# A change to a kernel

A Trainium2 kernel in Tile. Each change is traced through the code before it is run; then its result is given, and at the end why.

## The reference

~~~python
import math
import jax, jax.numpy as jnp
from jax import lax
import numpy as np
D_MODEL = 1024
BATCH = 1
SEQ = 512
DEPTH = 1
PLE_DIM = 256
CHUNK = 128
A_GROUPS = 8
A_GROUP_DIM = D_MODEL // A_GROUPS
A_WIDTH = A_GROUPS * A_GROUP_DIM
B_HEADS = 8
B_QK_DIM = 64
B_V_DIM = 2 * B_QK_DIM
B_QK_WIDTH = B_HEADS * 2 * B_QK_DIM
B_WIDTH = B_HEADS * B_V_DIM
Q_BLOCK = 128
ROPE_THETA = 10000.0
LN_EPS = 1e-5
RMS_EPS = 1e-5
DEEPNORM_ALPHA = (2 * DEPTH) ** 0.25
DEEPNORM_BETA = (8 * DEPTH) ** -0.25
IN_SIZES = (A_WIDTH, A_WIDTH, A_WIDTH, B_QK_WIDTH, B_QK_WIDTH, B_WIDTH, B_WIDTH, D_MODEL, D_MODEL)
IN_WIDTH = sum(IN_SIZES)
IN_OFFSETS = tuple(int(o) for o in np.cumsum(IN_SIZES)[:-1])
B_V_OFFSET = 3 * A_WIDTH + 2 * B_QK_WIDTH
kernel_name = "hybrid_gmlp_diffattn_gated_deepnorm"
def layer_norm(x, g, b):
    xf = x.astype(jnp.float32)
    mu = jnp.mean(xf, axis=-1, keepdims=True)
    xc = xf - mu
    var = jnp.mean(xc * xc, axis=-1, keepdims=True)
    y = xc * lax.rsqrt(var + LN_EPS) * g.astype(jnp.float32) + b.astype(jnp.float32)
    return y.astype(x.dtype)
def rms_norm(x, g):
    xf = x.astype(jnp.float32)
    y = xf * lax.rsqrt(jnp.mean(xf * xf, axis=-1, keepdims=True) + RMS_EPS) * g.astype(jnp.float32)
    return y.astype(x.dtype)
def rope_tables(positions, dim):
    inv_freq = ROPE_THETA ** (-jnp.arange(0, dim, 2, dtype=jnp.float32) / dim)
    ang = positions.astype(jnp.float32)[..., None] * inv_freq
    return jnp.cos(ang), jnp.sin(ang)
def apply_rope(t, cos, sin):
    c = cos[:, :, None, None, :].astype(t.dtype)
    s = sin[:, :, None, None, :].astype(t.dtype)
    t1, t2 = jnp.split(t, 2, axis=-1)
    return jnp.concatenate([t1 * c - t2 * s, t2 * c + t1 * s], axis=-1)
def diff_attention(q, k, v, lam):
    bn, s_len = q.shape[0], q.shape[1]
    nb = s_len // Q_BLOCK
    qb = q.reshape(bn, nb, Q_BLOCK, B_HEADS, 2, B_QK_DIM).transpose(1, 0, 2, 3, 4, 5)
    starts = jnp.arange(nb, dtype=jnp.int32) * Q_BLOCK
    kpos = jnp.arange(s_len, dtype=jnp.int32)
    def block(args):
        qblk, start = args
        qpos = start + jnp.arange(Q_BLOCK, dtype=jnp.int32)
        mask = kpos[None, :] <= qpos[:, None]
        sc = jnp.einsum("bqhmd,bkhmd->bhmqk", qblk, k,
                        preferred_element_type=jnp.float32)
        sc = jnp.where(mask, sc, -jnp.inf)
        pr = jax.nn.softmax(sc, axis=-1)
        a = pr[:, :, 0] - lam * pr[:, :, 1]
        return jnp.einsum("bhqk,bkhd->bqhd", a.astype(v.dtype), v)
    o = lax.map(block, (qb, starts))
    return o.transpose(1, 0, 2, 3, 4).reshape(bn, s_len, B_HEADS, B_V_DIM)
def setup_inputs(seed: int = 0) -> dict:
    key = jax.random.key(seed)
    ks = jax.random.split(key, 24)
    f32 = jnp.float32
    nrm = lambda k, shape, scale: jax.random.normal(k, shape, f32) * scale
    x = nrm(ks[0], (BATCH, SEQ, D_MODEL), 1.0)
    p = nrm(ks[1], (DEPTH, BATCH, SEQ, PLE_DIM), 1.0)
    offset = jax.random.randint(ks[2], (BATCH, 1), 0, 1024, dtype=jnp.int32)
    positions = offset + jnp.arange(SEQ, dtype=jnp.int32)[None, :]
    w_in = nrm(ks[3], (DEPTH, D_MODEL, IN_WIDTH), D_MODEL ** -0.5)
    w_in = w_in.at[:, :, B_V_OFFSET:B_V_OFFSET + B_WIDTH].multiply(DEEPNORM_BETA)
    a_ln_g = 1.0 + nrm(ks[4], (DEPTH, A_WIDTH), 0.05)
    a_ln_b = nrm(ks[5], (DEPTH, A_WIDTH), 0.02)
    a_w_s = nrm(ks[6], (DEPTH, A_GROUPS, CHUNK, CHUNK), CHUNK ** -0.5)
    a_b_s = 1.0 + nrm(ks[7], (DEPTH, A_GROUPS, CHUNK), 0.1)
    b_lam_q1 = nrm(ks[8], (DEPTH, B_QK_DIM), 0.1)
    b_lam_k1 = nrm(ks[9], (DEPTH, B_QK_DIM), 0.1)
    b_lam_q2 = nrm(ks[10], (DEPTH, B_QK_DIM), 0.1)
    b_lam_k2 = nrm(ks[11], (DEPTH, B_QK_DIM), 0.1)
    b_subln_g = 1.0 + nrm(ks[12], (DEPTH, B_V_DIM), 0.05)
    w_branch_a = nrm(ks[13], (DEPTH, A_WIDTH, D_MODEL), A_WIDTH ** -0.5 * DEEPNORM_BETA)
    w_branch_b = nrm(ks[14], (DEPTH, B_WIDTH, D_MODEL), B_WIDTH ** -0.5 * DEEPNORM_BETA)
    w_out = nrm(ks[15], (DEPTH, D_MODEL, D_MODEL), D_MODEL ** -0.5 * DEEPNORM_BETA)
    w_ple = nrm(ks[16], (DEPTH, PLE_DIM, D_MODEL), PLE_DIM ** -0.5 * DEEPNORM_BETA)
    w_ple_gate = nrm(ks[17], (DEPTH, D_MODEL, D_MODEL), D_MODEL ** -0.5)
    ln_g = 1.0 + nrm(ks[18], (DEPTH, D_MODEL), 0.05)
    ln_b = nrm(ks[19], (DEPTH, D_MODEL), 0.02)
    return {"x": x, "p": p, "positions": positions, "w_in": w_in,
            "a_ln_g": a_ln_g, "a_ln_b": a_ln_b, "a_w_s": a_w_s, "a_b_s": a_b_s,
            "b_lam_q1": b_lam_q1, "b_lam_k1": b_lam_k1, "b_lam_q2": b_lam_q2, "b_lam_k2": b_lam_k2,
            "b_subln_g": b_subln_g, "w_branch_a": w_branch_a, "w_branch_b": w_branch_b,
            "w_out": w_out, "w_ple": w_ple, "w_ple_gate": w_ple_gate,
            "ln_g": ln_g, "ln_b": ln_b}
def reference(x, p, positions, w_in, a_ln_g, a_ln_b, a_w_s, a_b_s,
              b_lam_q1, b_lam_k1, b_lam_q2, b_lam_k2, b_subln_g,
              w_branch_a, w_branch_b, w_out, w_ple, w_ple_gate, ln_g, ln_b):
    bn, s_len, _ = x.shape
    n_chunks = s_len // CHUNK
    cos, sin = rope_tables(positions, B_QK_DIM)
    causal_chunk = jnp.tril(jnp.ones((CHUNK, CHUNK), dtype=bool))
    for i in range(DEPTH):
        lam_init = 0.8 - 0.6 * math.exp(-0.3 * i)
        h = x @ w_in[i]
        ua, va, za, qh, kh, vh, zb, ga, gb = jnp.split(h, IN_OFFSETS, axis=-1)
        ua = jax.nn.gelu(ua, approximate=False)
        va = layer_norm(jax.nn.gelu(va, approximate=False), a_ln_g[i], a_ln_b[i])
        vc = va.reshape(bn, n_chunks, CHUNK, A_GROUPS, A_GROUP_DIM)
        ws = jnp.where(causal_chunk, a_w_s[i], 0.0)
        sa = jnp.einsum("gts,bnsgc->bntgc", ws, vc) + a_b_s[i].T[:, :, None]
        ya = ua * sa.reshape(bn, s_len, A_WIDTH) * jax.nn.silu(za)
        q = apply_rope(qh.reshape(bn, s_len, B_HEADS, 2, B_QK_DIM), cos, sin) * (B_QK_DIM ** -0.5)
        k = apply_rope(kh.reshape(bn, s_len, B_HEADS, 2, B_QK_DIM), cos, sin)
        lam = (jnp.exp(jnp.sum(b_lam_q1[i].astype(jnp.float32) * b_lam_k1[i].astype(jnp.float32)))
               - jnp.exp(jnp.sum(b_lam_q2[i].astype(jnp.float32) * b_lam_k2[i].astype(jnp.float32)))
               + lam_init)
        o = diff_attention(q, k, vh.reshape(bn, s_len, B_HEADS, B_V_DIM), lam)
        o = rms_norm(o, b_subln_g[i]) * (1.0 - lam_init)
        yb = o.reshape(bn, s_len, B_WIDTH) * jax.nn.silu(zb)
        merged = jax.nn.sigmoid(ga) * (ya @ w_branch_a[i]) + jax.nn.sigmoid(gb) * (yb @ w_branch_b[i])
        mix_out = merged @ w_out[i]
        ple = jax.nn.sigmoid(x @ w_ple_gate[i]) * (p[i] @ w_ple[i])
        x = layer_norm(DEEPNORM_ALPHA * x + mix_out + ple, ln_g[i], ln_b[i])
    return x
_drawn_inputs = setup_inputs
def setup_inputs(seed=0):
    import zlib
    import numpy as np
    out = dict(_drawn_inputs(seed))
    spreads = {}
    factors = {'a_ln_g': 36.242,
     'a_ln_b': 64.0,
     'a_b_s': 8.0,
     'b_lam_q1': 7.441,
     'b_lam_k1': 24.402,
     'b_lam_q2': 38.399,
     'b_lam_k2': 12.436,
     'b_subln_g': 21.502,
     'ln_b': 2.847}
    for name, (base, spread) in spreads.items():
        noise = np.random.default_rng([zlib.crc32(name.encode()), seed]).standard_normal(out[name].shape)
        drawn = base * np.exp(spread * noise) if base else spread * noise
        out[name] = __import__('jax').numpy.asarray(drawn.astype(out[name].dtype))
    for name, factor in factors.items():
        out[name] = (out[name] * factor).astype(out[name].dtype)
    return out
~~~

## The kernel

This version passes the check below. Parts that the changes do not touch are left out, as marked.

~~~python
import heapq
import math
from contextlib import ExitStack
import numpy as np
import concourse.bass as bass
import concourse.tile as tile
from concourse import mybir
from concourse._compat import with_exitstack
from concourse.masks import make_identity
F32 = mybir.dt.float32
F32R = mybir.dt.float32r
BF16 = mybir.dt.bfloat16
I32 = mybir.dt.int32
AF = mybir.ActivationFunctionType
OP = mybir.AluOpType
AX = mybir.AxisListType
P = 128
D = 1024
T = 512
KT = D // P
NT = T // P
NH = 8
DK = 64
HALF = DK // 2
PLE = 256
ALPHA = 2.0 ** 0.25
LAM_INIT = 0.2
EPS = 1e-5
BIG = 1e30
WARM = 9
GATE = 3
HIGH = (2,)
LOW = (12,)
ROPE = (2, 6, 8, 14, 18, 24)
EARLY = 1
BEGIN = 14
STRETCH = 1.0
PERIOD = (13, 16, 20, 23)
COMBINE = (10, 10, 13, 11)
TURN = (23, 24, 32, 27)
VALUES = (34, 36, 41, 41)
TAIL = (2, 14, 26, 44)
SPLITS = ((4, 7), (13, 16))
SPATIAL = (160, 22)
def two_pi_parts():
    rest, parts = 2.0 * math.pi, []
    for bits in (5, 1, 7, 7):
        e = math.floor(math.log2(rest)) - bits + 1
        q = math.floor(rest / 2.0 ** e) * 2.0 ** e
        parts.append(q)
        rest -= q
    parts.append(float(np.float32(rest)))
    return parts
def feature_units(off, n):
    return [("f", [off + g * P + c for c in range(P)]) for g in range(n)]
def rope_units(off, pair):
    out = []
    for a in range(2):
        cols = []
        for hd in range(2):
            for m in range(2):
                base = off + (2 * pair + hd) * P + m * DK + a * HALF
                cols += list(range(base, base + HALF))
        out.append(("f", cols))
    return out
def token_units(off):
    return [("t", off + c * T, kk) for c in range(2) for kk in range(4)]
UA, VA, ZA, QO, KO, VO, ZB, GA, GB = (i * D for i in range(9))
QUARTERS = {"11": (0, 1), "21": (2, 3), "12": (4, 5), "22": (6, 7)}
CHAINS = (("a", "11"), ("c", "21"), ("a", "12"), ("b", "22"), ("a", "22"), ("b", "12"), ("a", "21"))
def plan():
    units, steps = [], []
    def add(name, w, us):
        for u in us:
            steps.append((name, len(units), "", None))
            units.append((w, u))
    def quad(name, w, us):
        first, last = len(units), {}
        units.extend((w, u) for u in us)
        for chain, quarter in CHAINS:
            for j in range(2):
                steps.append((name, first + QUARTERS[quarter][j], chain, last.get((chain, j))))
                last[chain, j] = len(steps) - 1
    v = token_units(VO)
    for kk in range(4):
        add("v", "in", (v[kk], v[4 + kk]))
    for p in range(4):
        add("k", "in", rope_units(KO, p))
        add("q", "in", rope_units(QO, p))
        add("zb", "in", feature_units(ZB + 2 * p * P, 2))
        if p == 0:
            add("ua", "in", feature_units(UA, EARLY))
    add("ua", "in", feature_units(UA + EARLY * P, KT - EARLY))
    add("za", "in", feature_units(ZA, 8))
    quad("va", "in", token_units(VA))
    quad("ga", "in", token_units(GA))
    quad("gb", "in", token_units(GB))
    quad("pg", "pg", token_units(0))
    add("ple", "ple", [("p", 0), ("p", 1)])
    add("wa", "a", token_units(0))
    add("wb", "b", token_units(0))
    add("out", "out", token_units(0))
    return units, steps
UNITS, STEPS = plan()
FOLLOWS = {step[3]: i for i, step in enumerate(STEPS) if step[3] is not None}
def pack(ws):
    out = np.empty((len(UNITS), P, 1024), np.float32)
    for i, (w, u) in enumerate(UNITS):
        a = ws[w]
        if u[0] == "f":
            cols = u[1]
            if cols[-1] - cols[0] == P - 1:
                s = a[:, cols[0]:cols[0] + P]
            else:
                s = a[:, cols]
            out[i] = s.reshape(KT, P, P).transpose(1, 0, 2).reshape(P, 1024)
        elif u[0] == "t":
            _, c, kk = u
            s = a[2 * kk * P:(2 * kk + 2) * P, c:c + T]
            out[i] = s.reshape(2, P, T).transpose(1, 0, 2).reshape(P, 1024)
        else:
            s = a[:, u[1] * T:(u[1] + 1) * T]
            out[i] = s.reshape(2, P, T).transpose(1, 0, 2).reshape(P, 1024)
    return out
def bcast(ap, n, parts=P):
    return bass.AP(tensor=ap.tensor, offset=ap.offset, ap=[[0, parts], [1, n]])
@with_exitstack
def hybrid_layer(ctx: ExitStack, tc: tile.TileContext, a, out: bass.AP):
    nc = tc.nc
    pe, dve, act, pool, sp = nc.tensor, nc.vector, nc.scalar, nc.gpsimd, nc.sync
    ctx.enter_context(tc.manual_schedule())
    consts = ctx.enter_context(tc.tile_pool(name="consts", bufs=1))
    wraw = ctx.enter_context(tc.tile_pool(name="wraw", bufs=3))
    wsp = ctx.enter_context(tc.tile_pool(name="wsp", bufs=4))
    big = ctx.enter_context(tc.tile_pool(name="big", bufs=1))
    psum = ctx.enter_context(tc.tile_pool(name="psum", bufs=1, space=bass.MemoryType.PSUM))
    dram = ctx.enter_context(tc.tile_pool(name="dram", bufs=1, space=bass.MemoryType.DRAM))
    def pbank(tag, bufs):
        return psum.tile([P, T], F32, tag=tag, name=f"ps_{tag}", bufs=bufs)
    def pp():
        return pbank("pp", 3)
    def main_banks():
        return [pp(), pp(), pp(), pbank("tx", 1)]
    def other_banks():
        return [pbank("sc", 2), pbank("sc", 2), pbank("tr", 1), pbank("po", 1)]
    clock = [0, 0]
    agenda = []
    def later(n, fn, *args):
        clock[1] += 1
        heapq.heappush(agenda, (clock[0] + n, clock[1], fn, args))
    def product(ps, s, m, start, stop, read_within=False):
        pe.matmul(ps, s, m, start=start, stop=stop, skip_group_check=read_within)
        clock[0] += 1
        while agenda and agenda[0][0] <= clock[0]:
            _, _, fn, args = heapq.heappop(agenda)
            fn(*args)
    def flush():
        while agenda:
            _, _, fn, args = heapq.heappop(agenda)
            fn(*args)
    def three(ps, s_h, s_l, m_h, m_l, first, last, read_within=False):
        product(ps, s_h, m_h, first, False, read_within)
        product(ps, s_h, m_l, False, False, read_within)
        product(ps, s_l, m_h, False, last, read_within)
    W = a["w"]
    raw, split = {}, {}
    cursor = [0]
    def cut(h, l, x):
        act.activation(h, x, AF.Copy)
        dve.tensor_tensor(out=l, in0=x, in1=h.bitcast(F32), op=OP.subtract)
    sums = []
    def load(u, pieces=1):
        if u >= len(STEPS) or u in raw or STEPS[u][3] is not None:
            return
        _, unit, chain, _ = STEPS[u]
        if chain == "a":
            if not sums:
                return
            r = sums[0].tile([P, 1024], F32, name="wa", tag="wa", bufs=3)
        else:
            r = wraw.tile([P, 1024], F32, name="wr", tag="wr")
        n = 1024 // pieces
        raw[u] = r
        for j in range(pieces):
            sp.dma_start(out=r[:, j * n:(j + 1) * n], in_=W[unit][:, j * n:(j + 1) * n])
            yield
    def follow(u):
        if u in FOLLOWS:
            raw[FOLLOWS[u]] = raw[u]
            pool.dma_start(out=raw[u], in_=W[STEPS[FOLLOWS[u]][1]], accum_op=OP.add)
    def parts_of(u):
        h = wsp.tile([P, 1024], F32R, name="wh", tag="wh")
        l = wsp.tile([P, 1024], F32R, name="wl", tag="wl")
        split[u] = (h, l)
        return h, l
    def prep(u, pieces=1):
        if u < len(STEPS) and u not in split:
            run(load(u))
            h, l = parts_of(u)
            n = 1024 // pieces
            for j in range(pieces):
                s = slice(j * n, (j + 1) * n)
                cut(h[:, s], l[:, s], raw[u][:, s])
                yield
            follow(u)
    def spread(u, high=HIGH[0], low=LOW[0]):
        if u >= len(STEPS) or u in split:
            return
        h, l = parts_of(u)
        def high_part():
            act.activation(h, raw[u], AF.Copy)
        def low_part():
            dve.tensor_tensor(out=l, in0=raw[u], in1=h.bitcast(F32), op=OP.subtract)
            follow(u)
        later(high, high_part)
        later(low, low_part)
    def next_unit(name):
        u = cursor[0]
        assert STEPS[u][0] == name, (STEPS[u][0], name)
        cursor[0] += 1
        for g in (prep(u), prep(u + 1), prep(u + 2), load(u + 3), load(u + 4), load(u + 5)):
            run(g)
        spread(u + 3)
        return split.pop(u)
    def next_pair(name):
        u = cursor[0]
# ... lines 227 to 232 left out
        def ask(at, v, chains):
            if v < len(STEPS) and STEPS[v][2] in chains:
                later(at, lambda: run(load(v)))
# ... lines 236 to 243 left out
    def run(gen):
        for _ in gen:
            pass
    def feature_group(ps, name, mh, ml):
        h, l = next_unit(name)
        for k in range(KT):
            s = slice(k * P, (k + 1) * P)
            three(ps, h[:, s], l[:, s], mh[:, k, :], ml[:, k, :], k == 0, k == KT - 1)
    def token_chunk(banks, name, sh, sl):
        for k in range(KT):
            if k % 2 == 0:
                h, l = next_unit(name)
            m = slice((k % 2) * T, (k % 2 + 1) * T)
            for t in range(NT):
                ts = slice(t * P, (t + 1) * P)
                three(banks[t], sh[:, k, ts], sl[:, k, ts], h[:, m], l[:, m], k == 0, k == KT - 1)
    zeros = big.tile([P, T], BF16, name="zeros", tag="Y")
# ... lines 261 to 264 left out
    xh = big.tile([P, KT, T], F32R, name="xh", tag="X0")
    xl = big.tile([P, KT, T], F32R, name="xl", tag="X1")
    xr = big.tile([P, KT, T], F32, name="xr", tag="U")
# ... lines 268 to 270 left out
        sp.dma_start(out=xr[:, k, :], in_=a["xT"][k * P:(k + 1) * P, :])
# ... lines 272 to 281 left out
    ident = consts.tile([P, P], F32, name="ident")
    make_identity(nc, ident)
    mask = consts.tile([P, T], F32, name="mask")
# ... lines 285 to 287 left out
    mhalf = consts.tile([P, 8], F32, name="mhalf")
    pool.memset(mhalf, -0.5)
    halfpi = consts.tile([P, 1], F32, name="halfpi")
    pool.memset(halfpi, math.pi / 2)
    cs = consts.tile([P, T], F32, name="cs")
    sn = consts.tile([P, T], F32, name="sn")
    invf = consts.tile([P, 1], F32, name="invf")
    g08 = consts.tile([P, 1], F32, name="g08")
    lamv = consts.tile([P, 4, DK], F32, name="lamv")
    def load_constants():
        sp.dma_start(out=sn.bitcast(I32), in_=bcast(a["pos"], T))
        sp.dma_start(out=invf, in_=a["invf"])
        sp.dma_start(out=g08, in_=a["subln_g"].rearrange("a p -> p a"))
        for i, n in enumerate(("q1", "k1", "q2", "k2")):
            sp.dma_start(out=lamv[:, i, :], in_=bcast(a["lam_" + n], DK))
    yb = big.tile([P, NH, T], F32, name="yb", tag="Y")
    attn = ExitStack()
    ap_ = attn.enter_context(tc.tile_pool(name="attn", bufs=1))
    v = ap_.tile([P, NT, D], F32, name="v")
    def small(shape, name, bufs=6):
        return consts.tile(shape, F32, name=name, tag=name, bufs=bufs)
    def rope_tables():
        ang = ap_.tile([P, T], F32, name="ang", tag="m", bufs=6)
        n = ap_.tile([P, T], F32, name="nn", tag="m", bufs=6)
        magic = 1.5 * 2.0 ** 23
        near = float(np.float32(2 * math.pi))
        def angles():
            dve.tensor_copy(ang, sn.bitcast(I32))
            dve.tensor_scalar(out=ang, in0=ang, scalar1=invf[:, 0:1], scalar2=None, op0=OP.mult)
        def reduce(parts):
            dve.tensor_scalar(out=n, in0=ang, scalar1=1.0 / (2 * math.pi), scalar2=magic,
                              op0=OP.mult, op1=OP.add)
            dve.tensor_scalar(out=n, in0=n, scalar1=magic, scalar2=None, op0=OP.subtract)
            for c in parts:
                dve.scalar_tensor_tensor(out=ang, in0=n, scalar=-c, in1=ang, op0=OP.mult, op1=OP.add)
        def sines():
            pi32 = float(np.float32(math.pi))
            dve.tensor_scalar(out=ang, in0=ang, scalar1=pi32, scalar2=-pi32, op0=OP.min, op1=OP.max)
            dve.scalar_tensor_tensor(out=n, in0=ang, scalar=-1.0, in1=ang, op0=OP.mult, op1=OP.max)
            act.activation(sn, ang, AF.Sin)
            act.activation(cs, n, AF.Sin, bias=halfpi[:, 0:1], scale=-1.0)
# ... lines 329 to 333 left out
    neglam = consts.tile([P, 1], F32, name="neglam")
    def lam():
        d = small([P, 2], "lamd", 1)
        e = small([P, 2], "lame", 1)
        junk = small([P, DK], "junk", 1)
        for i in range(2):
            dve.tensor_tensor(out=junk, in0=lamv[:, 2 * i, :], in1=lamv[:, 2 * i + 1, :], op=OP.mult)
            dve.tensor_reduce(out=d[:, i:i + 1], in_=junk, axis=AX.X, op=OP.add)
        act.activation(e, d, AF.Exp)
        dve.tensor_tensor(out=neglam, in0=e[:, 1:2], in1=e[:, 0:1], op=OP.subtract)
        dve.tensor_scalar(out=neglam, in0=neglam, scalar1=-LAM_INIT, scalar2=None, op0=OP.add)
        dve.tensor_scalar(out=g08, in0=g08, scalar1=1.0 - LAM_INIT, scalar2=None, op0=OP.mult)
    def values_of_x():
        def out_of(c, t, bank):
            act.activation(v[:, t, c * T:(c + 1) * T], bank, AF.Copy)
        banks = (main_banks(), other_banks())
# ... lines 350 to 360 left out
    xsd = dram.tile([2, 8, P, T], F32, name="xsd")
    def quarter(k, t):
        return xr[:, k:k + 2, t * 2 * P:(t + 1) * 2 * P]
    def sums_of_x():
        made = {}
        def piece(kp, j):
# ... lines 367 to 370 left out
            m = ap_.tile([P, 2, 2 * P], F32, name="p0", tag="p0", bufs=3)
            h = ap_.tile([P, 2, 2 * P], F32R, name="p1", tag="p1", bufs=3)
            l = ap_.tile([P, 2, 2 * P], F32R, name="at", tag="at", bufs=2)
            made[j] = m
            dve.tensor_tensor(out=m, in0=x, in1=y, op=op)
            def store(i, part):
                act.dma_start(out=xsd[i, 2 * j + kp], in_=part.rearrange("p a b -> p (a b)").bitcast(F32))
            def high():
                act.activation(h, m, AF.Copy)
                store(0, h)
            def low():
                dve.tensor_tensor(out=l, in0=m, in1=h.bitcast(F32), op=OP.subtract)
                later(5, store, 1, l)
# ... lines 384 to 388 left out
    def rope(name, p):
        A, B = pp(), pp()
        m, parts = [], []
        def turn(bank, table):
            m.append(ap_.tile([P, T], F32, name="m", tag="m", bufs=6))
            dve.tensor_tensor(out=m[-1], in0=bank, in1=table, op=OP.mult)
        def join():
            pool.tensor_tensor(out=m[0], in0=m[0], in1=m[3], op=OP.subtract)
            pool.tensor_tensor(out=m[2], in0=m[2], in1=m[1], op=OP.add)
        def high():
            for j in range(2):
                h = ap_.tile([P, T], F32R, name=f"h{j}", tag=f"h{j}")
                act.activation(h, m[2 * j], AF.Copy)
                parts.append(h)
        def low():
            for j in range(2):
                l = ap_.tile([P, T], F32R, name=f"l{j}", tag=f"l{j}")
                pool.tensor_tensor(out=l, in0=m[2 * j], in1=parts[j].bitcast(F32), op=OP.subtract)
                parts.append(l)
        def stack():
            for hd in range(2):
                s = ap_.tile([P, 2, T], F32R, name=name, tag=name, bufs=3)
# ... lines 411 to 420 left out
        def swap(h):
            s = ap_.tile([P, 2, T], F32R, name="kx", tag="kx", bufs=3)
            stacks["kx", h] = s
            k = stacks["k", h]
            for b in range(2):
                sp.dma_start(out=s[b * DK:(b + 1) * DK, :, :].bitcast(F32),
                             in_=k[(1 - b) * DK:(2 - b) * DK, :, :].bitcast(F32))
# ... lines 428 to 437 left out
    def gate_b(p):
        banks = [pp(), pp()]
        for bank in banks:
            feature_group(bank, "zb", xh, xl)
        def out_of():
            for i, bank in enumerate(banks):
                act.activation(yb[:, 2 * p + i, :], bank, AF.Silu)
        later(GATE, out_of)
    def attention(p, begin, stretch=1.0):
        todo = {}
        def scores(h, i):
            n = (i + 1) * P
            N = max(n, 2 * P)
# ... lines 451 to 456 left out
            pr = [ap_.tile([P, T], F32, name=f"p{m}", tag=f"p{m}", bufs=3) for m in range(2)]
# ... lines 458 to 468 left out
        def combine(h, i):
# ... lines 470 to 476 left out
            dve.tensor_scalar(out=rho, in0=r1, scalar1=st[:, 2:3], scalar2=neglam[:, 0:1],
                              op0=OP.mult, op1=OP.mult)
            dve.reciprocal(out=todo["r0", h][:, i:i + 1], in_=st[:, 2:3])
            dve.scalar_tensor_tensor(out=pr[0][:, :n], in0=pr[1][:, :n], scalar=rho[:, 0:1],
                                     in1=pr[0][:, :n], op0=OP.mult, op1=OP.add)
            todo[h, i] = pr[0]
        def transposes(h, i):
            n = (i + 1) * P
            ad = todo[h, i]
            tr = pbank("tr", 1)
            for j in range(i + 1):
                pe.transpose(tr[:, j * P:(j + 1) * P], ad[:, j * P:(j + 1) * P], ident)
            at = ap_.tile([P, T], F32, name="at", tag="at", bufs=2)
            act.activation(at[:, :n], tr[:, :n], AF.Copy)
            todo[h, i] = at
        def values(h, i):
            at = todo.pop((h, i))
            if i == 0:
                todo["po", h] = pbank("po", 1)
            po = todo["po", h]
            for j in range(i + 1):
                pe.matmul(po[:, i * P:(i + 1) * P], at[:, j * P:(j + 1) * P],
                          v[:, j, h * P:(h + 1) * P], start=j == 0, stop=j == i)
        def squares(h):
            po = todo.pop(("po", h))
            r0 = todo.pop(("r0", h))
            on = ap_.tile([P, NT, P], F32, name="on", tag="on")
            dve.tensor_tensor(out=on, in0=po.rearrange("p (i d) -> p i d", i=NT),
                              in1=r0[:, :, None].to_broadcast([P, NT, P]), op=OP.mult)
            dve.tensor_scalar(out=on, in0=on, scalar1=2.0 ** 64, scalar2=-2.0 ** 64, op0=OP.min, op1=OP.max)
            sq = ap_.tile([P, NT, P], F32, name="sq", tag="at", bufs=2)
            act.activation(sq, on, AF.Square, scale=2.0 ** -8)
            todo["sq", h] = on, sq
        def norm(h):
# ... lines 511 to 514 left out
            dve.tensor_reduce(out=ss, in_=sq, axis=AX.X, op=OP.add)
            dve.tensor_scalar(out=ok, in0=ss, scalar1=2.0 ** 112, scalar2=None, op0=OP.is_lt)
            dve.tensor_scalar(out=ss, in0=ss, scalar1=2.0 ** 112, scalar2=2.0 ** 16 / P,
                              op0=OP.min, op1=OP.mult)
            dve.tensor_scalar(out=ss, in0=ss, scalar1=EPS, scalar2=None, op0=OP.add)
            pool.tensor_tensor(out=f, in0=ss, in1=mhalf[:, :NT], op=OP.pow)
            pool.tensor_tensor(out=f, in0=f, in1=ok, op=OP.mult)
            todo["f", h] = f
        def scale(h):
            on, _ = todo["sq", h]
            f = todo.pop(("f", h))
            pool.tensor_tensor(out=on, in0=on, in1=f[:, :, None].to_broadcast([P, NT, P]), op=OP.mult)
        def turned(h):
            on, _ = todo.pop(("sq", h))
            tr = pbank("tx" if h < NH - 1 else "tr", 1)
            for i in range(NT):
                pe.transpose(tr[:, i * P:(i + 1) * P], on[:, i, :], ident)
            act.activation(on, tr.rearrange("p (i d) -> p i d", i=NT), AF.Copy, scale=g08[:, 0:1])
            z = yb[:, h, :].rearrange("p (i d) -> p i d", i=NT)
            pool.tensor_tensor(out=z, in0=z, in1=on, op=OP.mult)
        at = begin
        for hd in range(2):
# ... lines 537 to 551 left out
    ua = big.tile([P, KT, T], F32, name="ua", tag="U")
    def ua_out(g, bank):
        act.activation(ua[:, g, :], bank, AF.Copy)
    def ua_groups(groups):
        for g in groups:
            bank = pp()
            feature_group(bank, "ua", xh, xl)
            later(2, ua_out, g, bank)
# ... lines 560 to 567 left out
    attention(3, BEGIN, STRETCH)
    ua_groups(range(EARLY, KT))
    def ua_gelu(g):
        act.activation(ua[:, g, :], ua[:, g, :], AF.Gelu)
    def za_groups(groups, tile_of):
        def gate_a(g, bank):
            sz = tile_of()
            act.activation(sz, bank, AF.Silu)
            def times():
                dve.tensor_tensor(out=ua[:, g, :], in0=ua[:, g, :], in1=sz, op=OP.mult)
            later(4, times)
        for g in groups:
            bank = pp()
            feature_group(bank, "za", xh, xl)
            later(2, gate_a, g, bank)
    for g in range(KT):
        later(4 + 2 * g, ua_gelu, g)
    za_groups(range(4), lambda: ap_.tile([P, T], F32, name="sz", tag="m", bufs=6))
    flush()
    attn.close()
    post = ctx.enter_context(tc.tile_pool(name="post", bufs=1))
    sums.append(post)
    def tmp(name):
        return post.tile([P, T], F32, name=name, tag="t", bufs=6)
    xsh = post.tile([P, 4, 4, 2 * P], F32R, name="xsh", tag="P0")
    xsl = post.tile([P, 4, 4, 2 * P], F32R, name="xsl", tag="P1")
    first_of_sums = min(u for u in range(len(STEPS)) if STEPS[u][2])
    for u in range(first_of_sums, first_of_sums + 2):
        run(load(u))
    def load_sum(c):
        for i, part in enumerate((xsh, xsl)):
            sp.dma_start(out=part[:, c].rearrange("p (e a) t -> p e (a t)", e=2).bitcast(F32),
                         in_=xsd[i, 2 * c:2 * c + 2].rearrange("e p t -> p e t"))
    for i, c in enumerate((0, 2, 1, 3)):
        later(30 + 26 * i, load_sum, c)
    va = post.tile([P, NT, D], F32, name="va", tag="V")
    ga_t = post.tile([P, D], F32, name="ga_t", tag="g")
    ba_t = post.tile([P, D], F32, name="ba_t", tag="b")
    aux = post.tile([P, 2, 8, P], F32, name="aux", tag="R")
    wsT, bst = aux[:, 0], aux[:, 1]
    def load_norms():
        pool.dma_start(out=ga_t, in_=bcast(a["a_ln_g"], D))
        pool.dma_start(out=ba_t, in_=bcast(a["a_ln_b"], D))
        pool.dma_start(out=wsT, in_=a["wsT"])
        pool.dma_start(out=bst.rearrange("p g t -> p (g t)"), in_=bcast(a["a_b_s"], D))
        pool.affine_select(out=wsT, in_=wsT, compare_op=OP.is_ge, fill=0.0, base=0,
                           pattern=[[0, 8], [1, P]], channel_multiplier=-1)
    za_groups(range(4, KT), lambda: tmp("sz"))
    def of_x(k0, t0):
        def at(t, k):
            ts = slice(t0 + t * P, t0 + (t + 1) * P)
            return xh[:, k0 + k, ts], xl[:, k0 + k, ts]
        return at
    def of_sum(c):
        def at(t, k):
            ts = slice(t * P, (t + 1) * P)
            return xsh[:, c, k, ts], xsl[:, c, k, ts]
        return at
    X11, X12, X22 = of_x(0, 0), of_x(4, 0), of_x(4, 2 * P)
    XS1, XS2, XN4, XS3 = (of_sum(c) for c in range(4))
    def quad(name, turn, place, done, last=None):
        pair = [pp(), pp()], [pp(), pbank("tx", 1)]
        X, Y = pair if turn else pair[::-1]
        Z = [pbank("sc", 2) for _ in range(2)]
        kept = {}
        def keep(key, bank):
            kept[key] = tmp(key[0])
            act.activation(kept[key], bank, AF.Copy)
        def block(c, t, first, second, op, spare):
            z = place(c, t)
            z = spare if z is None else z
            dve.tensor_tensor(out=z, in0=first, in1=second, op=op)
            later(2, done, c, t, z, z)
        def after1(t):
            keep(("s1", t), Y[t])
        def after2(t):
            s1 = kept.pop(("s1", t))
            block(0, t, X[t], s1, OP.add, s1)
        def after5(t):
            keep(("s5", t), Z[t])
        def after6(t):
            keep(("s2", t), Y[t])
            later(2, block_of_6, t)
        def block_of_6(t):
            s2 = kept.pop(("s2", t))
            block(1, t, Z[t], s2, OP.subtract, s2)
        def after7(t):
            s5 = kept.pop(("s5", t))
            block(1, 2 + t, s5, Y[t], OP.subtract, s5)
        def after4(t):
            z = place(0, 2 + t)
            done(0, 2 + t, tmp("z") if z is None else z, Y[t])
        steps = ((X11, Y, True, after1), (X12, X, True, after2), (XS1, Z, True, after5),
                 (XN4, Z, False, None), (XS2, Y, False, after6), (XS3, Y, False, after7),
                 (X22, Y, False, after4))
        for i, (x, bank, first, after) in enumerate(steps):
            w = next_pair(name)
            if i == 6 and last:
                last()
            for t in range(2):
                for k in range(4):
                    h, l = w[k // 2]
                    m = slice((k % 2) * T, (k % 2 + 1) * T)
                    three(bank[t], *x(t, k), h[:, m], l[:, m], first and k == 0, k == 3, True)
                if after:
                    later(1, after, t)
    def rstd_of(st):
        mv = small([P, 2], "mv")
        dve.bn_aggr(out=mv, in_=st)
        dve.tensor_scalar(out=mv[:, 1:2], in0=mv[:, 1:2], scalar1=EPS, scalar2=None, op0=OP.add)
        rs = small([P, 1], "rs")
        pool.tensor_tensor(out=rs, in0=mv[:, 1:2], in1=mhalf[:, 0:1], op=OP.pow)
        return mv, rs
    def va_done(c, t, z, source):
        act.activation(z, source, AF.Gelu)
    def va_norm(t):
        st = small([P, 2, 6], "vst", 4)
        z = va[:, t, :]
# ... lines 686 to 688 left out
        def centre():
            dve.scalar_tensor_tensor(out=z, in0=z, scalar=mv[:, 0:1], in1=ga_t,
                                     op0=OP.subtract, op1=OP.mult)
        def shift():
            dve.scalar_tensor_tensor(out=z, in0=z, scalar=rs[:, 0:1], in1=ba_t,
                                     op0=OP.mult, op1=OP.add)
        later(12, centre)
        later(24, shift)
    def spatial(g):
        sa = pbank("tr" if g % 2 else "po", 1)
        for t in range(NT):
            pe.matmul(sa[:, t * P:(t + 1) * P], va[:, t, g * P:(g + 1) * P], wsT[:, g, :],
                      start=True, stop=True)
        def gated():
            y = ua[:, g, :]
            y2 = tmp("y")
            dve.tensor_tensor(out=y2.rearrange("p (n t) -> p n t", n=NT),
                              in0=sa.rearrange("p (n t) -> p n t", n=NT),
                              in1=bst[:, None, g, :].to_broadcast([P, NT, P]), op=OP.add)
            dve.tensor_tensor(out=y, in0=y, in1=y2, op=OP.mult)
        later(4, gated)
    quad("va", True, lambda c, t: va[:, t, c * T:(c + 1) * T], va_done)
    load_norms()
    for t in range(NT):
        later(8 + 36 * t, va_norm, t)
    for g in range(KT):
        later(SPATIAL[0] + SPATIAL[1] * g, spatial, g)
    gates = {n: dram.tile([NT, 2, P, T], F32, name=f"gate_{n}") for n in ("ga", "gb")}
    def gate_done(name):
        def done(c, t, z, source):
            act.activation(z, source, AF.Sigmoid)
            sp.dma_start(out=gates[name][t, c], in_=z)
        return done
    quad("ga", False, lambda c, t: None, gate_done("ga"))
    quad("gb", True, lambda c, t: None, gate_done("gb"))
    base = post.tile([P, NT, D], F32, name="base", tag="V")
    ya = []
    def cut_ya(g):
        cut(ya[0][:, g, :], ya[1][:, g, :], ua[:, g, :])
    def begin_ya():
        ya.extend(post.tile([P, KT, T], F32R, name=n, tag=tag) for n, tag in (("yah", "P0"), ("yal", "P1")))
        for g in range(KT):
            later(2 + 6 * g, cut_ya, g)
    phl = post.tile([P, 2, 2, T], F32R, name="phl", tag="R")
    def cut_p():
        for k in range(2):
            pt = tmp("pt")
            sp.dma_start(out=pt, in_=a["pT"][k * P:(k + 1) * P, :])
            later(12, cut, phl[:, 0, k, :], phl[:, 1, k, :], pt)
    later(120, cut_p)
    def pg_done(c, t, z, source):
        act.activation(z, source, AF.Sigmoid)
    quad("pg", False, lambda c, t: base[:, t, c * T:(c + 1) * T], pg_done, begin_ya)
    def embed(c, t, bank):
        z = base[:, t, c * T:(c + 1) * T]
        dve.tensor_tensor(out=z, in0=bank, in1=z, op=OP.mult)
    def residue(c, t):
        z = base[:, t, c * T:(c + 1) * T]
        x = tmp("x")
        sp.dma_start(out=x, in_=a["x"][t * P:(t + 1) * P, c * T:(c + 1) * T])
        later(20, lambda: dve.scalar_tensor_tensor(out=z, in0=x, scalar=ALPHA, in1=z,
                                                   op0=OP.mult, op1=OP.add))
    for c in range(2):
        h, l = next_unit("ple")
        for t in range(NT):
            bank = pp()
            ts = slice(t * P, (t + 1) * P)
            for k in range(2):
                m = slice(k * T, (k + 1) * T)
                three(bank, phl[:, 0, k, ts], phl[:, 1, k, ts], h[:, m], l[:, m], k == 0, k == 1)
            later(1, embed, c, t, bank)
    for i in range(8):
        later(8 + 9 * i, residue, i % 2, i // 2)
    ybh = big.tile([P, KT, T], F32R, name="ybh", tag="X0")
    ybl = big.tile([P, KT, T], F32R, name="ybl", tag="X1")
    lg = post.tile([P, D], F32, name="lg", tag="g")
    lb = post.tile([P, D], F32, name="lb", tag="b")
    pool.dma_start(out=lg, in_=bcast(a["ln_g"], D))
    pool.dma_start(out=lb, in_=bcast(a["ln_b"], D))
    def cut_yb(g):
        cut(ybh[:, g, :], ybl[:, g, :], yb[:, g, :])
    am = big.tile([P, NT, D], F32, name="am", tag="U")
    gate = {}
    def load_gates(name, c):
        for t in range(NT):
            gate[name, c, t] = tmp("gate")
            sp.dma_start(out=gate[name, c, t], in_=gates[name][t, c])
    def am_out(c, t, bank):
        dve.tensor_tensor(out=am[:, t, c * T:(c + 1) * T], in0=bank, in1=gate.pop(("ga", c, t)), op=OP.mult)
    for g in range(KT):
        later(100 + 11 * g, cut_yb, g)
    for c in range(2):
        banks = main_banks() if c else other_banks()
        later(84 if c else 72, load_gates, "ga", c)
        token_chunk(banks, "wa", ya[0], ya[1])
        for t in range(NT):
            later(2 + 4 * t, am_out, c, t, banks[t])
    mh = post.tile([P, KT, T], F32R, name="mh", tag="P0")
    ml = post.tile([P, KT, T], F32R, name="ml", tag="P1")
    def merge(c, t, bank):
        m = gate.pop(("gb", c, t))
        dve.tensor_tensor(out=m, in0=bank, in1=m, op=OP.mult)
        dve.tensor_tensor(out=m, in0=m, in1=am[:, t, c * T:(c + 1) * T], op=OP.add)
        later(12, merge_turn, c, t, m)
    def merge_turn(c, t, m):
        bank = pp() if c else pbank("sc", 2)
        for j in range(4):
            pe.transpose(bank[:, j * P:(j + 1) * P], m[:, j * P:(j + 1) * P], ident)
        at = slice(4 * c, 4 * c + 4), slice(t * P, (t + 1) * P)
        turned = bank.rearrange("p (j t) -> p j t", j=4)
        act.activation(mh[:, at[0], at[1]], turned, AF.Copy)
        dve.tensor_tensor(out=ml[:, at[0], at[1]], in0=turned, in1=mh[:, at[0], at[1]].bitcast(F32),
                          op=OP.subtract)
    for c in range(2):
        banks = main_banks() if c else other_banks()
        later(72, load_gates, "gb", c)
        token_chunk(banks, "wb", ybh, ybl)
        for t in range(NT):
            later(2 + 6 * t, merge, c, t, banks[t])
    zst = [small([P, 2 if t < NT - 1 else 3, 6], "vst", 4) for t in range(NT)]
    def residual(t, piece, n, bank):
        z = base[:, t, piece * n:(piece + 1) * n]
        dve.tensor_tensor(out=z, in0=bank, in1=z, op=OP.add)
        dve.bn_stats(out=zst[t][:, piece if n == T else piece - 1, :], in_=z)
    def last_norm(t, cuts):
        mv, rs = rstd_of(zst[t])
        if t == 0:
            z, nb = base[:, t, :], small([P, 1], "nb", 1)
            dve.scalar_tensor_tensor(out=nb, in0=mv[:, 0:1], scalar=-1.0, in1=rs, op0=OP.mult, op1=OP.mult)
            act.activation(z, z, AF.Identity, bias=nb[:, 0:1], scale=rs[:, 0:1])
            pool.tensor_tensor(out=z, in0=z, in1=lg, op=OP.mult)
            def shift():
                pool.tensor_tensor(out=z, in0=z, in1=lb, op=OP.add)
                sp.dma_start(out=out[t * P:(t + 1) * P, :], in_=z)
            later(26, shift)
            return
        for c in cuts:
            z = base[:, t, c]
            dve.scalar_tensor_tensor(out=z, in0=z, scalar=mv[:, 0:1], in1=lg[:, c],
                                     op0=OP.subtract, op1=OP.mult)
        for c in cuts:
            z = base[:, t, c]
            dve.scalar_tensor_tensor(out=z, in0=z, scalar=rs[:, 0:1], in1=lb[:, c], op0=OP.mult, op1=OP.add)
            sp.dma_start(out=out[t * P:(t + 1) * P, c], in_=z)
    banks = other_banks()
    token_chunk(banks, "out", mh, ml)
    for t in range(NT):
        later(2 + 6 * t, residual, t, 0, T, banks[t])
    units = []
    for t in range(NT):
        ts = slice(t * P, (t + 1) * P)
        n = T if t < NT - 1 else T // 2
        for j in range(T // n):
            bank = pp()
            for k in range(KT):
                if len(units) <= k // 2:
                    units.append(next_unit("out"))
                h, l = units[k // 2]
                m = slice((k % 2) * T + j * n, (k % 2) * T + (j + 1) * n)
                three(bank[:, :n], mh[:, k, ts], ml[:, k, ts], h[:, m], l[:, m], k == 0, k == KT - 1)
            later(1, residual, t, T // n + j, n, bank[:, :n])
        later(1, last_norm, t, [slice(0, D)] if t < NT - 1 else [slice(0, T), slice(T, D)])
    flush()
def kernel(**inputs):
# ... lines 853 to 856 left out
    host = {
        "w": pack({"in": i["w_in"][0], "a": i["w_branch_a"][0], "b": i["w_branch_b"][0],
                   "out": i["w_out"][0], "ple": i["w_ple"][0], "pg": i["w_ple_gate"][0]}),
        "x": i["x"][0],
        "xT": i["x"][0].T,
        "pT": i["p"][0, 0].T,
        "pos": i["positions"],
        "invf": np.tile(inv_freq, 4)[:, None],
        "a_ln_g": i["a_ln_g"],
        "a_ln_b": i["a_ln_b"],
        "wsT": i["a_w_s"][0].transpose(2, 0, 1),
        "a_b_s": i["a_b_s"][0].reshape(1, D),
        "lam_q1": i["b_lam_q1"],
        "lam_k1": i["b_lam_k1"],
# ... lines 871 to 875 left out
    }
    nc = _bacc.Bacc("TRN2", target_bir_lowering=False, num_devices=1)
    arrays, args = {}, {}
    for name, v in host.items():
        arr = np.ascontiguousarray(v)
        arrays[f"in_{name}"] = arr
        args[name] = nc.dram_tensor(f"in_{name}", arr.shape, mybir.dt.from_np(arr.dtype),
                                    kind="ExternalInput").ap()
    out = nc.dram_tensor("out_0", (T, D), F32, kind="ExternalOutput").ap()
# ... lines 885 to 889 left out
~~~

## The check

Each version is built for the chip and then run in the instruction-level simulator with its race detector on. The run must end, and the outputs must be finite and agree with the reference within bounds. A version can fail by a data race, a semaphore race, a deadlock, NaN or inf, wrong values, a read of memory that it has not written, or a refusal by the build. The simulator fills memory that was never written with NaN and refuses most reads of bytes that still belong to an earlier tile. Tile gives a tile its slot at its first write; tiles of one tag take their slots in the order in which the code first writes them, while other ready work may be reordered; a deadlock over slots is found when the kernel is built.

## Change 1, to the kernel above

~~~diff
--- before.py
+++ after.py
@@ -28,7 +28,7 @@
 EPS = 1e-5
 BIG = 1e30
 WARM = 9
-GATE = 3
+GATE = 1
 HIGH = (2,)
 LOW = (12,)
 ROPE = (2, 6, 8, 14, 18, 24)
@@ -41,7 +41,7 @@
 VALUES = (34, 36, 41, 41)
 TAIL = (2, 14, 26, 44)
 SPLITS = ((4, 7), (13, 16))
-SPATIAL = (160, 22)
+SPATIAL = (222, 22)
 def two_pi_parts():
     rest, parts = 2.0 * math.pi, []
     for bits in (5, 1, 7, 7):
@@ -96,9 +96,9 @@
     quad("ga", "in", token_units(GA))
     quad("gb", "in", token_units(GB))
     quad("pg", "pg", token_units(0))
-    add("ple", "ple", [("p", 0), ("p", 1)])
+    add("ple", "ple", [("p", 1), ("p", 0)])
+    add("wb", "b", token_units(0))
     add("wa", "a", token_units(0))
-    add("wb", "b", token_units(0))
     add("out", "out", token_units(0))
     return units, steps
 UNITS, STEPS = plan()
@@ -605,13 +605,14 @@
     ba_t = post.tile([P, D], F32, name="ba_t", tag="b")
     aux = post.tile([P, 2, 8, P], F32, name="aux", tag="R")
     wsT, bst = aux[:, 0], aux[:, 1]
-    def load_norms():
-        pool.dma_start(out=ga_t, in_=bcast(a["a_ln_g"], D))
-        pool.dma_start(out=ba_t, in_=bcast(a["a_ln_b"], D))
-        pool.dma_start(out=wsT, in_=a["wsT"])
-        pool.dma_start(out=bst.rearrange("p g t -> p (g t)"), in_=bcast(a["a_b_s"], D))
+    def mask_ws():
         pool.affine_select(out=wsT, in_=wsT, compare_op=OP.is_ge, fill=0.0, base=0,
                            pattern=[[0, 8], [1, P]], channel_multiplier=-1)
+    later(140, sp.dma_start, wsT, a["wsT"])
+    later(164, sp.dma_start, ga_t, bcast(a["a_ln_g"], D))
+    later(188, sp.dma_start, ba_t, bcast(a["a_ln_b"], D))
+    later(212, sp.dma_start, bst.rearrange("p g t -> p (g t)"), bcast(a["a_b_s"], D))
+    later(240, mask_ws)
     za_groups(range(4, KT), lambda: tmp("sz"))
     def of_x(k0, t0):
         def at(t, k):
@@ -708,12 +709,11 @@
             dve.tensor_tensor(out=y, in0=y, in1=y2, op=OP.mult)
         later(4, gated)
     quad("va", True, lambda c, t: va[:, t, c * T:(c + 1) * T], va_done)
-    load_norms()
     for t in range(NT):
-        later(8 + 36 * t, va_norm, t)
+        later(8 + 54 * t, va_norm, t)
     for g in range(KT):
         later(SPATIAL[0] + SPATIAL[1] * g, spatial, g)
-    gates = {n: dram.tile([NT, 2, P, T], F32, name=f"gate_{n}") for n in ("ga", "gb")}
+    gates = {n: dram.tile([NT, 2, P, T], F32, name=f"gate_{n}") for n in ("ga", "gb", "pg")}
     def gate_done(name):
         def done(c, t, z, source):
             act.activation(z, source, AF.Sigmoid)
@@ -721,74 +721,76 @@
         return done
     quad("ga", False, lambda c, t: None, gate_done("ga"))
     quad("gb", True, lambda c, t: None, gate_done("gb"))
-    base = post.tile([P, NT, D], F32, name="base", tag="V")
     ya = []
     def cut_ya(g):
         cut(ya[0][:, g, :], ya[1][:, g, :], ua[:, g, :])
     def begin_ya():
         ya.extend(post.tile([P, KT, T], F32R, name=n, tag=tag) for n, tag in (("yah", "P0"), ("yal", "P1")))
-        for g in range(KT):
-            later(2 + 6 * g, cut_ya, g)
-    phl = post.tile([P, 2, 2, T], F32R, name="phl", tag="R")
-    def cut_p():
+    phl = []
+    def load_p():
+        phl.append(post.tile([P, 2, 2, T], F32R, name="phl", tag="R"))
         for k in range(2):
             pt = tmp("pt")
             sp.dma_start(out=pt, in_=a["pT"][k * P:(k + 1) * P, :])
-            later(12, cut, phl[:, 0, k, :], phl[:, 1, k, :], pt)
-    later(120, cut_p)
-    def pg_done(c, t, z, source):
-        act.activation(z, source, AF.Sigmoid)
-    quad("pg", False, lambda c, t: base[:, t, c * T:(c + 1) * T], pg_done, begin_ya)
+            later(16 + 4 * k, cut, phl[0][:, 0, k, :], phl[0][:, 1, k, :], pt)
+    later(110, load_p)
+    quad("pg", False, lambda c, t: None, gate_done("pg"), begin_ya)
+    base = post.tile([P, NT, D], F32, name="base", tag="V")
+    gate = {}
+    def load_gate(name, c, t):
+        gate[name, c, t] = tmp("gate")
+        sp.dma_start(out=gate[name, c, t], in_=gates[name][t, c])
     def embed(c, t, bank):
-        z = base[:, t, c * T:(c + 1) * T]
-        dve.tensor_tensor(out=z, in0=bank, in1=z, op=OP.mult)
+        dve.tensor_tensor(out=base[:, t, c * T:(c + 1) * T], in0=bank, in1=gate.pop(("pg", c, t)), op=OP.mult)
     def residue(c, t):
         z = base[:, t, c * T:(c + 1) * T]
         x = tmp("x")
         sp.dma_start(out=x, in_=a["x"][t * P:(t + 1) * P, c * T:(c + 1) * T])
         later(20, lambda: dve.scalar_tensor_tensor(out=z, in0=x, scalar=ALPHA, in1=z,
                                                    op0=OP.mult, op1=OP.add))
-    for c in range(2):
+    ybh = big.tile([P, KT, T], F32R, name="ybh", tag="X0")
+    ybl = big.tile([P, KT, T], F32R, name="ybl", tag="X1")
+    def cut_yb(g):
+        cut(ybh[:, g, :], ybl[:, g, :], yb[:, g, :])
+    banks = other_banks(), main_banks()
+    for t in range(NT):
+        load_gate("pg", 1, t)
+    for g in range(KT):
+        later(4 + 8 * g, cut_yb, g)
+    for c in (1, 0):
         h, l = next_unit("ple")
         for t in range(NT):
-            bank = pp()
             ts = slice(t * P, (t + 1) * P)
             for k in range(2):
                 m = slice(k * T, (k + 1) * T)
-                three(bank, phl[:, 0, k, ts], phl[:, 1, k, ts], h[:, m], l[:, m], k == 0, k == 1)
-            later(1, embed, c, t, bank)
-    for i in range(8):
-        later(8 + 9 * i, residue, i % 2, i // 2)
-    ybh = big.tile([P, KT, T], F32R, name="ybh", tag="X0")
-    ybl = big.tile([P, KT, T], F32R, name="ybl", tag="X1")
+                three(banks[c][t], phl[0][:, 0, k, ts], phl[0][:, 1, k, ts], h[:, m], l[:, m], k == 0, k == 1)
+            later(1, embed, c, t, banks[c][t])
+            if c:
+                later(4, load_gate, "pg", 0, t)
     lg = post.tile([P, D], F32, name="lg", tag="g")
     lb = post.tile([P, D], F32, name="lb", tag="b")
     pool.dma_start(out=lg, in_=bcast(a["ln_g"], D))
     pool.dma_start(out=lb, in_=bcast(a["ln_b"], D))
-    def cut_yb(g):
-        cut(ybh[:, g, :], ybl[:, g, :], yb[:, g, :])
-    am = big.tile([P, NT, D], F32, name="am", tag="U")
-    gate = {}
-    def load_gates(name, c):
-        for t in range(NT):
-            gate[name, c, t] = tmp("gate")
-            sp.dma_start(out=gate[name, c, t], in_=gates[name][t, c])
-    def am_out(c, t, bank):
-        dve.tensor_tensor(out=am[:, t, c * T:(c + 1) * T], in0=bank, in1=gate.pop(("ga", c, t)), op=OP.mult)
+    mb = big.tile([P, NT, D], F32, name="mb", tag="Y")
+    def mb_out(c, t, bank):
+        dve.tensor_tensor(out=mb[:, t, c * T:(c + 1) * T], in0=bank, in1=gate.pop(("gb", c, t)), op=OP.mult)
     for g in range(KT):
-        later(100 + 11 * g, cut_yb, g)
+        later(100 + 11 * g, cut_ya, g)
+    for i in range(8):
+        later(48 + 16 * i, residue, i % 2, i // 2)
     for c in range(2):
         banks = main_banks() if c else other_banks()
-        later(84 if c else 72, load_gates, "ga", c)
-        token_chunk(banks, "wa", ya[0], ya[1])
         for t in range(NT):
-            later(2 + 4 * t, am_out, c, t, banks[t])
-    mh = post.tile([P, KT, T], F32R, name="mh", tag="P0")
-    ml = post.tile([P, KT, T], F32R, name="ml", tag="P1")
+            later(64 + 6 * t, load_gate, "gb", c, t)
+        token_chunk(banks, "wb", ybh, ybl)
+        for t in range(NT):
+            later(2 + 4 * t, mb_out, c, t, banks[t])
+    mh = big.tile([P, KT, T], F32R, name="mh", tag="X0")
+    ml = big.tile([P, KT, T], F32R, name="ml", tag="X1")
     def merge(c, t, bank):
-        m = gate.pop(("gb", c, t))
+        m = gate.pop(("ga", c, t))
         dve.tensor_tensor(out=m, in0=bank, in1=m, op=OP.mult)
-        dve.tensor_tensor(out=m, in0=m, in1=am[:, t, c * T:(c + 1) * T], op=OP.add)
+        dve.tensor_tensor(out=m, in0=m, in1=mb[:, t, c * T:(c + 1) * T], op=OP.add)
         later(12, merge_turn, c, t, m)
     def merge_turn(c, t, m):
         bank = pp() if c else pbank("sc", 2)
@@ -801,8 +803,9 @@
                           op=OP.subtract)
     for c in range(2):
         banks = main_banks() if c else other_banks()
-        later(72, load_gates, "gb", c)
-        token_chunk(banks, "wb", ybh, ybl)
+        for t in range(NT):
+            later(64 + 6 * t, load_gate, "ga", c, t)
+        token_chunk(banks, "wa", ya[0], ya[1])
         for t in range(NT):
             later(2 + 6 * t, merge, c, t, banks[t])
     zst = [small([P, 2 if t < NT - 1 else 3, 6], "vst", 4) for t in range(NT)]
~~~

### Trace

**Step 1. The hunks in order.**
- `GATE` 3→1: tick of `out_of` in `gate_b` (pp banks, yb).
- `SPATIAL` 160→222: reads va, wsT and bst; banks tr and po.
- Plan: ple units reversed, wb before wa.
- `load_norms` is replaced by timed SP DMAs into aux, ga_t and ba_t, with the mask on Pool at 240.
- `va_norm` spacing goes from 36 to 54.
- `gates` gains "pg" in DRAM. pg results go there, and base (tag V) comes later.
- phl (tag R) is created in `load_p` at 110. The `cut_ya` calls move after ple.
- ple: c runs (1, 0), with `other_banks` and `main_banks`. pg gates are reloaded through tag t.
- ybh/ybl (X0/X1) are cut during ple. mb takes tag Y, mh/ml take X0/X1, and ua keeps U.
- wb runs first, then wa, with gates loaded one by one.

**Step 2. GATE.** Does `out_of` read an unfinished bank? It is registered after both `feature_group` calls, so every matmul into the two banks is already issued, and Tile gives ACT the wait. Releasing the pp banks sooner cannot starve `rope`. Its write to yb still precedes the multiply in `turned`.

**Step 3. Plan against consumers.** `next_unit` asserts names. The call order is ple, ple, wb×8, wa×8, out, and the plan has the same order. Unit ("p", 1) packs columns 512..1023 and comes first; the loop is `for c in (1, 0)`, so c=1 gets it. wb multiplies ybh, and `mb_out` pops "gb". wa multiplies ya, and `merge` pops "ga". The sum is the reference's.

**Step 4. Norm constants.** The late za groups give 4·24 = 96 products and va gives 7·2·4·3 = 168. Ticks 140, 164, 188 and 212 fall in va, as does the mask at 240 (va ends at 264). `dma_start(wsT, a["wsT"])` is positional out, in. `bcast` on SP is a form already used for `sn`. There is no cast or accumulate, so HWDGE is legal; the Trainium skill's DMA page ties only those two to GpSimd. The first use of ga_t is `centre` at 264+8+12, after its DMA. wsT is masked before `spatial`.

**Step 5. va_norm before spatial.** Counting from the end of va: t=3 starts at 8+162 = 170, centre at 182, shift at 194. Lines 686 to 688 are left out, but `later(12, centre)` and `later(24, shift)` are printed. Spatial g=0 fires at 222 and g=7 at 376, with `gated` at 380. ga and gb take 336, so g=7 lies 40 products into pg. Its bank is tr, while the pg quad uses only pp, tx and sc.

**Step 6. Tags R and V.** phl's first write is the cut at 336+110+16 = 462, and aux is last read at 380. base's first write is `embed` after pg (504+7), and va is last read at 376. Both old tenants have finished in program order.

**Step 7. Are the pg gates read before they are written?** Let tick 0 be the start of pg. Blocks (1,0) and (1,1) are stored near 113 and 125, and (1,2), (1,3) near 135 and 147. The immediate `load_gate("pg", 1, t)` calls come at 168, so all four are stored. Block (0,3) comes from `after4(1)` at 169, outside the quad loop. Its reload is `later(4, load_gate, "pg", 0, t)` for t=3, at 168+24+4 = 196. Block (0,0) was stored near 40 and is read at 178. Tile sees write then read on the DRAM tile and adds the completion wait. That the queue is the same would not have ordered them.

**Step 8. Tag t, six slots: can a seventh tile be needed?**
- pg: at 110, s5(0), s5(1), s2(0), pt0 and pt1 make 5. At 121, s2(0) has gone and s2(1) has come: 5. pt0 and pt1 end at 126 and 130.
- After pg: four gates at 168 plus z at 169 make 5. `embed(1,0)` at 175 frees one before the load at 178, so about four stay live.
- wb, counting from B = 216: residue tiles live 48–68, 64–84, 80–100, 96–116, and so on. gb gates start at 64, 70, 76, 82 and end at 98, 102, 106, 110. At 82: x1, x2 and four gates make 6. At 96: x2, x3 and four gates make 6, and at 98 one goes. At 112, x4 meets x3 only.
- c=1: gates start at 160, 166, 172, 178. At 160: x6, x7 and one gate; at 178: x7 and four gates make 5.

Would strict rotation change this? The order is x0, x1, g0, g1, g2, x2, g3. g3 takes the slot of x0 (ended 68), x3 takes x1's (84), x4 takes g0's (98), and x7 takes x2's (100). Every predecessor has ended, so neither policy needs a future reader.

- wa: gates load from B+256 and merge tiles end by 320, while the c=1 gates start at 352. At most four are live.

**Step 9. PSUM.** pg with turn False has Y = two pp and X = pp, tx. The first ple product (169) writes a pp before `after4(1)` is traced. `Y[0]` was read at 157 and `X[0]` long before, so a slot is free. The next pp comes at 175, after 169. ple c=0 uses sc, sc, tr, po, and its `embed(0,3)` fires at 217. wb c=0 first writes po at 226 and sc at 217, the latter's tenant having been read at 199. Then main and other banks alternate, with `mb_out` c=0 done by B+110 and wa c=0 starting at B+192. `merge_turn` c=0 takes an sc at 302 after its merge at 290.

**Step 10. X0/X1.** `cut_yb(0)` fires at 172, and pg's last X22 matmul is product 168. Cut g comes at 172+8g and wb reads k=g from 216+12g, so g=7 is cut at 228 against 300. The next tenant, mh, is first written at B+302, and wb's last read of ybh is at B+192. out's k=4 is read 48 products after wa, while the last c=1 turn comes at 2+18+12 = 32.

**Step 11. Y, P0/P1, U.** yb is last read at B+12, and mb is first written at B+98. Both hold 4096 fp32 per partition. yah/yal are first written at B+100. xsh was last read in XS3, whose products end at pg tick 144. The last `cut_ya` is at B+177, and wa begins at B+192. ua is updated last at 380, before any cut. No later tile now claims U.

**Step 12. residue and embed.** `embed` writes base up to B+1. The first residue add is at B+68, the last at B+180, and `residual` comes in out. All base ranges are written before being read. lg and lb take g and b at B, well after `shift` at 194.

**Step 13. Weighing.** No count went over and no read preceded its write. The riskiest access is the seventh-tile question in tag t, where exactly six are live at B+82 and B+96. It is closed by `later(48 + 16 * i, residue, ...)` with its add at +20, together with `later(2 + 4 * t, mb_out, ...)`. Next is the pg reload through DRAM, closed by `later(4, load_gate, "pg", 0, t)` coming after tick 169. The left-out lines of `next_pair` and `va_norm` remain unseen. The forecast is that the version passes.

Verdict before the run: it passes the check (chance of passing: 88 in 100).

### Result

The version passed the check.

## Why change 1 passed

A near version produced NaN or inf:

~~~text
NonfiniteError: gate_pg_3509 has 65536 nan elements, 100%
~~~

From that version to this one:

~~~diff
--- before.py
+++ after.py
@@ -97,5 +97,5 @@
     quad("gb", "in", token_units(GB))
     quad("pg", "pg", token_units(0))
-    add("ple", "ple", [("p", 0), ("p", 1)])
+    add("ple", "ple", [("p", 1), ("p", 0)])
     add("wb", "b", token_units(0))
     add("wa", "a", token_units(0))
@@ -755,8 +755,8 @@
     banks = other_banks(), main_banks()
     for t in range(NT):
-        load_gate("pg", 0, t)
+        load_gate("pg", 1, t)
     for g in range(KT):
         later(4 + 8 * g, cut_yb, g)
-    for c in range(2):
+    for c in (1, 0):
         h, l = next_unit("ple")
         for t in range(NT):
@@ -766,6 +766,6 @@
                 three(banks[c][t], phl[0][:, 0, k, ts], phl[0][:, 1, k, ts], h[:, m], l[:, m], k == 0, k == 1)
             later(1, embed, c, t, banks[c][t])
-            if c == 0:
-                later(4, load_gate, "pg", 1, t)
+            if c:
+                later(4, load_gate, "pg", 0, t)
     lg = post.tile([P, D], F32, name="lg", tag="g")
     lb = post.tile([P, D], F32, name="lb", tag="b")
~~~

In the pg `quad`, block (0,3) is stored last. Its `after4(1)` is registered when product 168 has been issued and runs at 169, after `quad` has returned. The reloads `load_gate("pg", 1, t)` are issued in program order right after `quad`, at 168. They are safe because the c=1 blocks were stored near 113, 125, 135 and 147. Block (0,3) is reloaded by `later(4, load_gate, "pg", 0, t)` at 196, after its store at 169.

The near version loads `("pg", 0, t)` for all four t at 168. The read of `gates["pg"][3, 0]` then stands before its write in the code. Tile orders a read behind writes already traced, so nothing makes this read wait for a later one. The message reports 65536 NaN elements, 100%, under the name `gate_pg`; 128 × 512 = 65536 is one block. It does not print the block index, but the count at 168 leaves only (0,3), since (0,2) is stored at 157. The NaN fill of unwritten memory is the check's stated rule.

The order `for c in (1, 0)` and the units `[("p", 1), ("p", 0)]` must change together, so that c=1 still meets columns 512 to 1023.

The trace in hindsight. The forecast was right. Step 7 decided it: it put `after4(1)` at 169, outside the quad loop, and the immediate c=1 loads at 168. The near version's message confirms that this edge is real. Recounted: the six live tiles of tag t at B+82 and B+96, the `cut_yb` ticks 172 to 228, and the reload at 196 all hold. Step 13 placed the tag t slots above the pg reload; the near run shows the reload to be the place that breaks, and the pass settles that the slots build. Step 5 leaned on the left-out lines of `va_norm`, and step 13 left `next_pair` unseen; the pass covers both in the simulator only. A chip run is not run.

To carry over. When results deferred with `later` go through a DRAM scratch tile and are reloaded right after the producing loop, compute the tick of the last store and check that each reload is issued after it, block by block.
